# A change to a kernel

A Trainium2 kernel in Tile. Each change is traced through the code before it is run; then its result is given, and at the end why.

## The inputs

From the reference program:

~~~python
D_MODEL = 1024
BATCH = 1
SEQ = 512
DEPTH = 1
HEAD_DIM = 64
NSA_HEADS = 8
NSA_KV_HEADS = 2
SWA_HEADS = 8
SWA_KV_HEADS = 2
N_HEADS = NSA_HEADS + SWA_HEADS
MIX_WIDTH = N_HEADS * HEAD_DIM
CMP_LEN = 32
CMP_STRIDE = 16
CMP_HIDDEN = 128
SEL_LEN = 64
N_SEL = 16
NSA_WINDOW = 512
NSA_Q_BLOCK = 64
SWA_WINDOW = 128
SWA_Q_BLOCK = 128
D_FF = 2816
CONV_W = 3
PLE_DIM = 256
RMS_EPS = 1e-6
NEG_INF = -1e30
FORCE_BONUS = 1e6
NSA_Q_W = NSA_HEADS * HEAD_DIM
NSA_KV_W = NSA_KV_HEADS * HEAD_DIM
NSA_GATE_W = 3 * NSA_HEADS
SWA_Q_W = SWA_HEADS * HEAD_DIM
SWA_KV_W = SWA_KV_HEADS * HEAD_DIM
IN_SPLITS = [NSA_Q_W] + [NSA_KV_W] * 6 + [NSA_GATE_W, SWA_Q_W, SWA_KV_W, SWA_KV_W]
IN_WIDTH = sum(IN_SPLITS)
IN_SPLIT_POINTS = [int(v) for v in np.cumsum(IN_SPLITS)[:-1]]
kernel_name = 'hybrid_nsa_swa_sink_convffn_block'
_drawn_inputs = setup_inputs
def setup_inputs(seed: int = 0) -> dict:
    key = jax.random.key(seed)
    ks = jax.random.split(key, 24)
    f32 = jnp.float32
    L = DEPTH
    def nrm(k, shape, scale):
        return jax.random.normal(k, shape, f32) * scale
    def gain(k):
        return 1.0 + 0.02 * jax.random.normal(k, (L, D_MODEL), f32)
    return {
        'x': nrm(ks[0], (BATCH, SEQ, D_MODEL), 1.0),
        'p': nrm(ks[1], (DEPTH, BATCH, SEQ, PLE_DIM), 1.0),
        'attn_pre_g': gain(ks[2]),
        'w_in': nrm(ks[3], (L, D_MODEL, IN_WIDTH), D_MODEL ** -0.5),
        'cmp_pe_k': nrm(ks[4], (L, CMP_LEN, HEAD_DIM), 0.02),
        'cmp_w1_k': nrm(ks[5], (L, CMP_LEN * HEAD_DIM, CMP_HIDDEN), (CMP_LEN * HEAD_DIM) ** -0.5),
        'cmp_w2_k': nrm(ks[6], (L, CMP_HIDDEN, HEAD_DIM), CMP_HIDDEN ** -0.5),
        'cmp_pe_v': nrm(ks[7], (L, CMP_LEN, HEAD_DIM), 0.02),
        'cmp_w1_v': nrm(ks[8], (L, CMP_LEN * HEAD_DIM, CMP_HIDDEN), (CMP_LEN * HEAD_DIM) ** -0.5),
        'cmp_w2_v': nrm(ks[9], (L, CMP_HIDDEN, HEAD_DIM), CMP_HIDDEN ** -0.5),
        'sinks': nrm(ks[10], (L, SWA_HEADS), 1.0),
        'w_o': nrm(ks[11], (L, MIX_WIDTH, D_MODEL), MIX_WIDTH ** -0.5),
        'attn_post_g': gain(ks[12]),
        'mlp_pre_g': gain(ks[13]),
        'w_gate_up': nrm(ks[14], (L, D_MODEL, 2 * D_FF), D_MODEL ** -0.5),
        'conv_w': nrm(ks[15], (L, CONV_W, D_FF), CONV_W ** -0.5),
        'conv_b': nrm(ks[16], (L, D_FF), 0.01),
        'w_down': nrm(ks[17], (L, D_FF, D_MODEL), D_FF ** -0.5),
        'mlp_post_g': gain(ks[18]),
        'w_ple': nrm(ks[19], (L, PLE_DIM, D_MODEL), PLE_DIM ** -0.5),
        'w_ple_gate': nrm(ks[20], (L, D_MODEL, D_MODEL), D_MODEL ** -0.5),
    }
def setup_inputs(seed=0):
    import zlib
    import numpy as np
    out = dict(_drawn_inputs(seed))
    spreads = {}
    factors = {'cmp_pe_k': 8.0,
     'cmp_pe_v': 6.058,
     'attn_post_g': 3.629,
     'mlp_pre_g': 3.42,
     'conv_b': 23.411,
     'mlp_post_g': 18.652}
    for name, (base, spread) in spreads.items():
        noise = np.random.default_rng([zlib.crc32(name.encode()), seed]).standard_normal(out[name].shape)
        drawn = base * np.exp(spread * noise) if base else spread * noise
        out[name] = __import__('jax').numpy.asarray(drawn.astype(out[name].dtype))
    for name, factor in factors.items():
        out[name] = (out[name] * factor).astype(out[name].dtype)
    return out
~~~

## The kernel

This version passes the check below. Parts that the changes do not touch are left out, as marked.

~~~python
from bisect import insort
from contextlib import contextmanager
import numpy as np
import concourse.bass as bass
import concourse.tile as tile
from concourse import mybir
F32 = mybir.dt.float32
F32R = mybir.dt.float32r
I32 = mybir.dt.int32
AF = mybir.ActivationFunctionType
ALU = mybir.AluOpType
P = 128
T = 512
D = 1024
KC = D // P
NFF = 22
NQT = T // P
HD = 64
NCMP = 32
EPS = 1e-6
BIG = 1e34
SLOPES = [float(np.float32(2.0 ** (-(h + 1) / 2.0))) for h in range(16)]
C_GPRE, C_GPOST, C_GMLP, C_GMPOST = 0, 8, 16, 24
C_CW = 32
C_CB = C_CW + 3 * NFF
C_SINK = C_CB + NFF
C_PEK = C_SINK + 8
C_PEV = C_PEK + 16
NCOL = C_PEV + 16
URGENT = -100000
# ... lines 31 to 36 stand in the diff
DIRECT = 3
NB = 4
H = T // 2
HALF = [slice(h * H, (h + 1) * H) for h in range(2)]
TCARGS = dict(schedule_with_timeline_sim=True)
WARM = 9
EARLY = 5
PAIRS = 2
THIRD = (NCMP + 2 * T) // 3
UNITS = 3
SHIFT = {("l", 4): 0.88, ("pe2", 2): -4.0, ("v", 4): 1.95, ("oe", 3): -1.52, ("e", 3): 1.52, ("s", 4): -0.33,
         ("pm", 2): 1.91, ("pn", 2): -0.47, ("g", 4): 1.14, ("oh", 2): 0.97, ("fe", 3): 0.12, ("rc", 3): -1.18,
         ("gc", 2): 1.04, ("m", 4): 0.11, ("n", 4): -2.1}
ORDER = [(k, g, qt) for k in "ns" for g in range(2) for qt in (3, 0, 2, 1)]
PLE_PS = ["mm", "s", "mm", "s", "mm", "s", "o", "s"]
ETAG = ["pt", "u", "u", "u"]
LATE_PS = ["mm", "s", "mm", "s", "s", "mm", "s", "s"]
CYC = ["s", "o", "t", "t", "s", "mm", "s", "mm"]
class Plan:
    LAG = 0.17
    LAGPE = 0.33
    def __init__(self, rooms):
        self.rooms = rooms
        self.ops = {}
        self.users = {}
        self.busy = {p: [] for p in rooms}
    def held(self, room, token):
        self.users[token] = set()
        self.busy[room].append(token)
    def add(self, name, eng, us, rank, f, after=(), take=(), use=(), land=0.0, beside=None):
        assert name not in self.ops, name
        if rank < 100:
            rank += SHIFT.get((name[0], len(name)), 0.0)
        self.ops[name] = (eng, us, rank, f, [a for a in after if a], list(take), land, beside)
        for _, token in take:
            self.users.setdefault(token, set()).add(name)
        for token in use:
            self.users.setdefault(token, set()).add(name)
    def order(self, free):
        ops, done, out, rel = self.ops, {}, [], {}
        todo, uses, then, since, left = {}, {}, {}, {}, {}
        open_ = {t: set(u) for t, u in self.users.items()}
        for t, u in self.users.items():
            for n in u:
                uses.setdefault(n, []).append(t)
        for name, op in ops.items():
            after = set(op[4])
            left[name], since[name] = len(after), 0.0
            for a in after:
                assert a in ops, (name, a)
                then.setdefault(a, []).append(name)
        rank = lambda n: ops[n][2]
        for name in sorted(ops, key=rank):
            if not left[name]:
                todo.setdefault(ops[name][0], []).append(name)
        never = 1e9
        def ready(name):
            t, take = since[name], ops[name][5]
            for room in {r for r, _ in take}:
                k = sum(r == room for r, _ in take)
                ends = sorted(rel.get(x, never) for x in self.busy[room])
# ... lines 98 to 101 left out
        while len(out) < len(ops):
            best = None
            for eng, names in todo.items():
                pick, f = None, free.get(eng, 0.0)
                for name in names:
                    r = ready(name)
                    if r >= never:
                        continue
# ... lines 110 to 116 left out
            assert best, {e: n[:3] for e, n in todo.items()}
            t, name, eng = best
            op = ops[name]
            todo[eng].remove(name)
# ... lines 121 to 124 left out
            out.append((t, name))
            for room, token in op[5]:
                self.busy[room] = [x for x in self.busy[room] if rel.get(x, never) > t] + [token]
            for token in uses.get(name, ()):
                open_[token].discard(name)
                if not open_[token]:
                    rel[token] = max(done[u] + (self.LAGPE if ops[u][0] == "PE" else self.LAG) for u in self.users[token])
            for n in then.get(name, ()):
# ... lines 133 to 135 left out
                if not left[n]:
                    insort(todo.setdefault(e, []), n, key=rank)
        self.done = done
        return out
    def emit(self, **free):
        for _, name in self.order(free):
            self.ops[name][3]()
class Block:
    def __init__(self, tc, io, ctx):
        self.tc = tc
        self.nc = tc.nc
        self.io = io
        en = ctx.enter_context
        self.cp = en(tc.tile_pool(name="const", bufs=1))
        self.up = en(tc.tile_pool(name="u", bufs=1))
        self.wrp = en(tc.tile_pool(name="wr", bufs=2))
        self.rp = en(tc.tile_pool(name="rb", bufs=2))
        self.sp = en(tc.tile_pool(name="s", bufs=4))
        self.tp = en(tc.tile_pool(name="tiny", bufs=2))
        self.dp = en(tc.tile_pool(name="away", bufs=1, space=bass.MemoryType.DRAM))
        self.pp = en(tc.tile_pool(name="ps", bufs=1, space=bass.MemoryType.PSUM))
        self.n = 0
        self.ordered = False
# ... lines 159 to 164 left out
        keep = tc.cur_priority
# ... lines 166 to 169 left out
    def nm(self, s):
        self.n += 1
        return f"{self.phase}_{s}_{self.n}"
    def u(self, shape, dtype=F32, tag="u"):
        return self.up.tile(shape, dtype, tag=tag, name=self.nm("u"), bufs=SLOTS[tag])
    def s(self, shape, dtype=F32, tag="s"):
        return self.sp.tile(shape, dtype, tag=tag, name=self.nm("s"), bufs={"s": 4, "as": 2}[tag])
    def tiny(self, shape, tag, dtype=F32, bufs=2):
        return self.tp.tile(shape, dtype, tag=tag, name=self.nm(tag), bufs=bufs)
    def ps(self, tag):
        bufs = {"mm": 2, "s": 3, "t": 2, "o": 1}[tag]
        return self.pp.tile([P, T], F32, tag=tag, name=self.nm("ps" + tag), bufs=bufs)
    ROT = ["mm", "s", "t", "mm", "s", "t", "s", "o"]
    def weight(self, src, n=1024, hi_by="act", lo="dve", tag="wh", early=False, keep=False):
        nc = self.nc
        raw = self.raw(src, n) if not early else src
        tags = tag if isinstance(tag, tuple) else (tag, tag)
        hi, lw = (self.up.tile([P, n], F32R, tag=t, name=self.nm("wh"), bufs=SLOTS[t]) for t in tags)
        if hi_by == "act":
            h = nc.scalar.activation(hi, raw, AF.Copy)
        else:
            h = nc.vector.tensor_copy(hi, raw)
        eng = nc.vector if lo == "dve" else nc.gpsimd
        l = eng.tensor_sub(lw, raw, hi.bitcast(F32))
        if keep:
            self.tc.keep_in_program_order(h)
            self.tc.keep_in_program_order(l)
        return hi, lw
    def raw(self, src, n=1024, tag="wr"):
        t = (self.wrp.tile([P, n], F32, tag="wr", name=self.nm("wr")) if tag == "wr" else self.u([P, n], F32, tag))
        self.nc.sync.dma_start(t, src)
        return t
    def mm3(self, ps, wt, off, x, start, stop, keep=False):
        mm = self.nc.tensor.matmul
        hi = wt[0][:, off : off + P]
        lo = wt[1][:, off : off + P]
        r = mm(ps, hi, x[:, 0, :], start=start, stop=False)
        if keep or self.ordered:
            self.tc.keep_in_program_order(r)
        mm(ps, lo, x[:, 0, :], start=False, stop=False)
        mm(ps, hi, x[:, 1, :], start=False, stop=stop)
    def gemm_steps(self, ps, wt, xs, start=True, stop=True):
# ... lines 212 to 215 left out
    def gemm(self, *a, **k):
        for _ in self.gemm_steps(*a, **k):
            pass
    def rstd(self, acc, cname, copy=True):
# ... lines 220 to 222 left out
    def rstd_col(self, acc, cname, tag="t"):
        nc = self.nc
        ps = self.ps(tag)
        n = acc.shape[1] // P
        for tb in range(n):
            r = nc.tensor.matmul(ps[:, tb : tb + 1], acc[:, tb * P : (tb + 1) * P], self.ones, start=True, stop=True)
            if tb == 0:
                self.tc.keep_in_program_order(r)
        v = self.tiny([P, n], "rv")
        nc.vector.tensor_scalar(v, ps[:, 0:n], 1.0 / D, EPS, op0=ALU.mult, op1=ALU.add)
        y = self.cp.tile([P, n], F32, name=cname + "c")
        nc.gpsimd.tensor_tensor(y, v, self.mhalf[:, 0:n], op=ALU.pow)
        return y
# ... lines 236 to 247 left out
    def square_acc(self, acc, src, first, last=False, eng=None):
        nc = self.nc
        if first:
            nc.scalar.activation(acc, src, AF.Square)
        else:
            sq = self.s([P, src.shape[1]])
            nc.scalar.activation(sq, src, AF.Square)
            (eng or (nc.vector if last else nc.gpsimd)).tensor_add(acc, acc, sq)
# ... lines 256 to 269 left out
        warm = self.ps("mm")
# ... lines 271 to 307 left out
    def load_x(self):
# ... lines 309 to 312 left out
        acc = self.s([P, T])
        keep = self.tc.keep_in_program_order
        raws = []
        for c in range(KC):
# ... lines 317 to 320 left out
            wr = self.u([P, 408])
            keep(nc.sync.dma_start(wr, self.io["wv"][c]))
            raws.append((xt, wr))
        def squares(c):
            if c == 0:
                keep(nc.scalar.activation(acc, raws[0][0], AF.Square))
            else:
                sq = self.s([P, T])
                keep(nc.scalar.activation(sq, raws[c][0], AF.Square))
                keep(nc.vector.tensor_add(acc, acc, sq))
        for c, (xt, wr) in enumerate(raws):
# ... lines 332 to 349 left out
    def v_natural(self):
# ... lines 351 to 365 left out
        self.gate = self.cp.tile([P, NQT, 24], F32, name="gate")
# ... lines 367 to 380 left out
    def proj(self, wt, f=None):
        nc = self.nc
        ps = self.ps("mm")
# ... lines 384 to 408 left out
    def compress_in(self, w, c_pe):
# ... lines 410 to 412 left out
        wt = self.weight(w)
        ps = self.ps("mm")
# ... lines 415 to 419 left out
        for g in range(2):
            gs = slice(g * 64, g * 64 + 64)
# ... lines 422 to 425 left out
        xs = self.u([P, 2, T], F32R, "pt")
# ... lines 427 to 432 left out
    def compress(self, hi, lo, w1):
# ... lines 434 to 438 left out
        for half in range(2):
            w1t = self.weight(w1[half], early=True)
            for cc in range(4):
                c = half * 4 + cc
                wh, wl = (w[:, cc * 256 : cc * 256 + 256] for w in w1t)
# ... lines 444 to 449 left out
    def compress_hidden(self, rs):
# ... lines 451 to 453 left out
        pt = self.ps("t")
# ... lines 455 to 467 left out
        self.ordered = True
        for _ in self.proj_q(self.proj_weight(f), f):
            pass
        self.ordered = False
# ... lines 472 to 502 left out
    def scale_rows(self, ap, col, gate=1.0):
        self.tc.keep_in_program_order(self.nc.gpsimd.tensor_scalar(ap, ap, col, gate, op0=ALU.mult, op1=ALU.mult))
    def score(self, o, lhs, kh, kl):
        keep = self.tc.keep_in_program_order
        keep(self.nc.tensor.matmul(o, lhs, kh, start=True, stop=False))
        keep(self.nc.tensor.matmul(o, lhs, kl, start=False, stop=True))
    def soft(self, dst, src, bias, slope, first, out):
        self.tc.keep_in_program_order(self.nc.vector.tensor_tensor_reduce(
            dst, src, bias, op0=ALU.add, op1=ALU.min, scale=slope, scalar=first, accum_out=out))
    def exp(self, p, nm, sm):
        self.tc.keep_in_program_order(self.nc.scalar.activation(p, p, AF.Exp, bias=nm, scale=-1.0, accum_out=sm))
    def plan_units(self, plan, qready):
        nc, a = self.nc, plan.add
        keep = self.tc.keep_in_program_order
# ... lines 517 to 519 left out
        units = ORDER
        self.mixt = [None] * 4
        group = [[] for _ in range(4)]
        for i, (kind, g, qt) in enumerate(units):
# ... lines 524 to 544 left out
            def begin(f, phase=phase):
# ... lines 546 to 550 left out
            if kind == "n":
# ... lines 552 to 558 left out
                for r in range(4):
                    x = S + r / 4
                    f = 2 * g + r // 2
                    def scores(r, b, seg, u=u, kh=kh, kl=kl, f=f, qt=qt, first=tile_p, small=small):
# ... lines 563 to 566 left out
                        ps = u["ps", r, b] = self.ps("s")
                        k0, w, m = seg
                        if m == 1:
                            ks = [t.rearrange("p a n -> p (a n)")[:, k0 : k0 + w] for t in (kh, kl)]
                            o = ps[:, :w]
                        else:
                            ks = [t[:, :, k0 : k0 + w] for t in (kh, kl)]
# ... lines 574 to 587 left out
                    for b, pieces in enumerate(where):
                        d0 = 0
                        for e, (sb, c0, w) in enumerate(pieces):
                            last = e == len(pieces) - 1
# ... lines 592 to 633 left out
                blocks = [(b, kb) for b in range(2) for kb in range(qt + 1)] + [(2, 0)]
            else:
# ... lines 636 to 649 left out
                            u["ps", r // 2] = self.ps("s")
# ... lines 651 to 670 left out
                blocks = [(0, b) for b in range(n // P)]
            nb = len(blocks)
            u["left"] = 2 * nb - (kind == "n")
            for j, (b, kb) in enumerate(blocks):
# ... lines 675 to 680 left out
                def turn(j=j, b=b, kb=kb, u=u, per=per, kind=kind):
                    pt = u["pt", j] = self.ps("t")
# ... lines 683 to 685 left out
                    for r in range(4):
                        if kind == "s":
                            src = u["pk", 0][:, r, kb * P : (kb + 1) * P]
                        else:
                            src = u["pk", r // per][:, r % per, b, kb * P : (kb + 1) * P]
                        keep(nc.tensor.transpose(pt[:, r * P : (r + 1) * P], src, self.ident))
                def high(j=j, u=u):
                    t = u["t", j] = self.u([P, 2, T], F32R, "pt")
                    keep(nc.scalar.activation(t[:, 0, :], u["pt", j], AF.Copy))
                def low(j=j, u=u):
                    t = u["t", j]
                    keep(nc.vector.tensor_sub(t[:, 1, :], u["pt", j], t[:, 0, :].bitcast(F32)))
# ... lines 698 to 711 left out
                    keep(nc.vector.tensor_sub(place(r, True, t), u["pt", j][32 * r : 32 * r + 32, :P], place(r, False, t).bitcast(F32)))
# ... lines 713 to 736 left out
            products = [n for n in plan.ops if n[0] == "v" and n[1] == i]
# ... lines 738 to 745 left out
                keep(nc.vector.tensor_add(u["of"][e * 64 : e * 64 + 64], pr[:, :, e, :], ur[:, :, e, :]))
# ... lines 747 to 752 left out
                keep(nc.gpsimd.tensor_sub(d[1], u["of"], d[0].bitcast(F32)))
# ... lines 754 to 766 left out
    def plan_projections(self, plan, order, due, given):
        nc, io, a = self.nc, self.io, plan.add
        keep = self.tc.keep_in_program_order
        ready = {}
        for n, f in enumerate(order):
            z = {"w": given.get(f)}
            rank = 1000 + 10 * n
            def load(f=f, z=z):
                z["raw"] = self.wrp.tile([P, D], F32, tag="wr", name=self.nm("wr"))
                keep(nc.sync.dma_start(z["raw"], io["win"][f]))
            def high(z=z):
                z["w"] = [self.u([P, D], F32R, "wh") for _ in range(2)]
                keep(nc.scalar.activation(z["w"][0], z["raw"], AF.Copy))
            def low(z=z):
                keep(nc.gpsimd.tensor_sub(z["w"][1], z["raw"], z["w"][0].bitcast(F32)))
# ... lines 782 to 784 left out
                    z["ps"] = self.ps("mm")
                self.mm3(z["ps"], z["w"], c * P, self.xg[c], c == 0, c == KC - 1, keep=True)
            def finish(part, f=f, z=z):
                self.phase = "fill"
                if part == 0:
                    z["v"] = self.s([P, T])
                    if f == 8:
                        keep(nc.vector.tensor_mul(z["v"], z["ps"], self.r1b))
                    else:
                        keep(nc.vector.scalar_tensor_tensor(z["v"], z["ps"], self.qscale[:, f : f + 1], self.r1b,
                                                            op0=ALU.mult, op1=ALU.mult))
                elif part == 1:
                    z["t"] = self.u([P, 2, T], F32R, "tt")
                    keep(nc.scalar.activation(z["t"][:, 0, :], z["v"], AF.Copy))
                else:
                    keep(nc.gpsimd.tensor_sub(z["t"][:, 1, :], z["v"], z["t"][:, 0, :].bitcast(F32)))
            def move(m, f=f, z=z):
                t = z["t"]
                if f == 8:
                    g, part, half = m // 4, m // 2 % 2, m % 2
                    d, x = self.ks[part][half * 64 : half * 64 + 64, g, :], t[g * 64 : g * 64 + 64, part, :]
                else:
                    if m == 0:
                        self.q[f] = self.u([P, 2, T], F32R)
                    half, part = ((0, 0), (0, 1), (1, 1), (1, 0))[m]
# ... lines 810 to 820 left out
            for c in range(KC):
                last = c == KC - 1
# ... lines 823 to 834 left out
    def plan_out(self, plan, mixed):
        nc, io, a = self.nc, self.io, plan.add
        keep = self.tc.keep_in_program_order
        self.mo = []
        self.x1 = []
        z = {}
        def load(c, half):
            t = z["raw", c, half] = self.wrp.tile([P, 4 * P], F32, tag="wr", name=self.nm("wr"))
            keep(nc.sync.dma_start(t, io["wo"][c][:, half * 4 * P : half * 4 * P + 4 * P]))
        def high(c, half, tag):
            t = z["w", c, half] = [self.u([P, 4 * P], F32R, tag) for _ in range(2)]
            keep(nc.scalar.activation(t[0], z["raw", c, half], AF.Copy))
        def low(c, half, eng):
            hi, lo = z["w", c, half]
            keep(eng.tensor_sub(lo, z["raw", c, half], hi.bitcast(F32)))
# ... lines 850 to 852 left out
                z["ps", c, first] = self.ps(tag)
# ... lines 854 to 859 left out
        def out(c, first):
            if first == 0 and c % 2 == 0:
                self.mo.append(self.u([P, 2, T]))
            m = self.mo[c // 2][:, c % 2, :]
            if first == 0:
                keep(nc.scalar.activation(m, z["ps", c, 0], AF.Copy))
            else:
                keep(nc.vector.tensor_add(m, m, z["ps", c, first]))
# ... lines 868 to 872 left out
            keep((nc.vector if c > 5 else nc.gpsimd).tensor_add(z["sq", 0], z["sq", 0], z["sq", c]))
        for c in range(KC):
            for half in range(2):
# ... lines 876 to 879 left out
                wt = [("owt", c, half, i) for i in range(2)]
# ... lines 881 to 885 left out
                for ks in groups:
                    first, last = ks[0], ks[-1]
# ... lines 888 to 905 left out
    def plan_norm(self, plan, z):
        nc, io, a = self.nc, self.io, plan.add
        keep = self.tc.keep_in_program_order
        mm = nc.tensor.matmul
        phase = "r2"
        at = slice
# ... lines 912 to 916 left out
        def load(key, src, room):
            t = self.wrp.tile([P, D], F32, tag="wr", name=self.nm("wr")) if room == "wr" else self.u([P, D], F32, room)
            z["raw", key] = t
            if len(src.shape) == 3:
                t = t.rearrange("p (a t) -> p a t", a=2)
            keep(nc.sync.dma_start(t, src))
        def high(key, tags):
            z["w", key] = [self.u([P, D], F32R, t) for t in tags]
            keep(nc.scalar.activation(z["w", key][0], z["raw", key], AF.Copy))
        def low(key, eng):
            keep(eng.tensor_sub(z["w", key][1], z["raw", key], z["w", key][0].bitcast(F32)))
# ... lines 928 to 932 left out
        for n, (key, src, room, tags, rank) in enumerate(parts):
            early = room == "u"
# ... lines 935 to 939 left out
        def back(j):
            self.x1.append(self.u([P, 2, T], F32, "p"))
            keep(nc.sync.dma_start(self.x1[j], io["xT"][:, 2 * j : 2 * j + 2, :]))
# ... lines 943 to 946 left out
        def ple(i):
            ps = z["ple", i] = self.ps(PLE_PS[i])
            wh, wl = z["w", f"ple{i // 4}"]
# ... lines 950 to 1004 left out
        def last():
            self.acc3 = self.s([P, T])
            keep(nc.vector.tensor_add(self.acc3, self.mo[0][:, 0, :], self.mo[0][:, 1, :]))
        def products(c, part):
            if c == 0 and part == 0:
                self.pss = [self.ps(t) for t in ("s", "mm", "s", "mm")]
            x = self.h2[c][:, part, :]
            for i, ps in enumerate(self.pss):
                for k in range(2 - part):
                    keep(mm(ps, z["w", f"up{i}"][k][:, c * P : c * P + P], x, start=c + part + k == 0, stop=c == KC - 1 and part == 1))
# ... lines 1015 to 1035 left out
    def attention(self):
        io = self.io
# ... lines 1038 to 1044 left out
        self.kn = [[self.u([P, 2, NCMP + T], F32R, "kn") for i in range(2)] for g in range(2)]
# ... lines 1046 to 1058 left out
        self.ks = [self.u([P, 2, T], F32R) for _ in range(2)]
        plan = Plan({"p": 6, "P": 3, "ps": 3, "pt": 2, "po": 1, "mm": 2, "wr": 2, "wh": 6, "tt": 2, "s": 4, "as": 2, "un": UNITS, "u": 26, "kn": 4, "pair": PAIRS})
# ... lines 1061 to 1073 left out
        for i, (kind, _, qt) in enumerate(ORDER):
# ... lines 1075 to 1087 left out
        plan.emit(PE=0.0, SP=-8.0, DVE=2.0, ACT=1.0, POOL=-1.0)
    def norm_half(self, h, r, g, mo, x1, hs):
        nc = self.nc
        keep = self.tc.keep_in_program_order
# ... lines 1092 to 1110 left out
    def back(self, d, tag):
        t = self.u(list(d.shape), F32, tag)
        self.nc.sync.dma_start(t, d)
        return t
# ... lines 1115 to 1148 left out
    def token_sums(self):
        nc = self.nc
        Q = KC // 2
# ... lines 1152 to 1154 left out
        for p in range(Q):
# ... lines 1156 to 1165 left out
            tiles = [self.u([P, 2, T], F32R) for _ in range(4)]
# ... lines 1167 to 1173 left out
        self.x1 = [self.away(x) for x in self.x1]
    def up_rest(self, pending):
        nc, io = self.nc, self.io
        self.phase = "strassen"
        keep = self.tc.keep_in_program_order
        mm = nc.tensor.matmul
        vec, act = nc.vector, nc.scalar
        Q, W = KC // 2, D // 2
        sub, add = vec.tensor_sub, vec.tensor_add
        plan = []
        at = lambda t, f: plan.append((t, len(plan), f))
        start, base = {}, 0.0
        js = range(NPLAIN, NFF)
# ... lines 1187 to 1189 left out
        w, st = {}, {}
        def bank():
            self.nps += 1
            return self.ps(CYC[(self.nps - 1) % 8])
        def load(j):
            w[j] = x = {"m": []}
            for i in range(2):
                t = self.u([P, D], F32, "tt") if i else self.wrp.tile([P, D], F32, tag="wr", name=self.nm("wr"))
                keep(nc.sync.dma_start(t, io["gu"][2 * j + i]))
                x["m"].append(t)
        def high(j, k, src, tags):
            hi, lo = (self.u([P, D], F32R, t) for t in tags)
            w[j][k] = (hi, lo, src)
            keep(act.activation(hi, src, AF.Copy))
        def low(j, k):
            hi, lo, src = w[j][k]
            keep(sub(lo, src, hi.bitcast(F32)))
        def sums(j, n):
            m0, m1 = w[j]["m"]
            if n == 0:
                w[j]["s13"] = self.u([P, D], F32, "pt")
                keep(add(w[j]["s13"][:, :W], m1[:, :W], m1[:, W:]))
            s13 = w[j]["s13"]
            if n == 1:
                w[j]["s24"] = self.u([P, D], F32, "tt")
                keep(sub(w[j]["s24"][:, :W], s13[:, :W], m0[:, :W]))
            if n == 2:
                keep(sub(w[j]["s24"][:, W:], m0[:, W:], w[j]["s24"][:, :W]))
            if n == 3:
                keep(sub(s13[:, W:], m0[:, :W], m1[:, :W]))
# ... lines 1220 to 1225 left out
        def product(j, n):
# ... lines 1227 to 1231 left out
            if k < 3:
                hi, lo = (t[:, i * W : i * W + W] for t in w[j][k][:2])
# ... lines 1234 to 1236 left out
            for p in range(Q):
                x = self.ht[p][b]
                o = slice(p * P, p * P + P)
                r = mm(ps, hi[:, o], x[:, 0, :], start=fresh and p == 0, stop=False, skip_group_check=not fresh)
                if p == 0:
                    keep(r)
                mm(ps, lo[:, o], x[:, 0, :], start=False, stop=False, skip_group_check=not fresh)
                mm(ps, hi[:, o], x[:, 1, :], start=False, stop=p == Q - 1, skip_group_check=not fresh)
        def evict(j, n):
            z = st[j]
            a = self.am[j % 2]
            if n == 0:
                z["s"] = self.sp.tile([P, H], F32, tag="s1", name=self.nm("s1"), bufs=2)
                keep(act.activation(z["s"], z["p"][0], AF.Copy))
                z["e"] = self.s([P, 2, H], tag="as")
            if n in (1, 3):
                keep(act.activation(z["e"][:, n // 2, :], z["p"][0], AF.Copy))
            if n == 2:
                keep(add(a[:, 2 : 2 + H], z["s"], z["p"][1]))
            if n == 4:
                keep(add(z["e"][:, 1, :], z["e"][:, 1, :], z["p"][2]))
            if n == 6:
                keep(add(a[:, 2 + H :], z["e"][:, 0, :], z["p"][2]))
        def plain(j, i):
            ps = bank()
            st[j]["p"].append(ps)
            self.ordered = True
            self.gemm(ps, w[j][i][:2], self.hn)
            self.ordered = False
        def conv(j, n):
            a, z = self.am[j % 2], st[j]
# ... lines 1268 to 1271 left out
            elif n < 3:
                keep(vec.scalar_tensor_tensor(z["c"], a[:, 2 - n : T + 2 - n], wk(2 - n), z["c"], op0=ALU.mult,
                                              op1=ALU.add))
            else:
                keep(act.activation(z["c"], z["c"], AF.Gelu_apprx_tanh))
        def finish(j):
            z = st[j]
            y = self.y_room(j)
            if j in SEVEN:
                for i, u in enumerate((z["p"][0], z["e"][:, 1, :])):
                    t = slice(i * H, i * H + H)
                    keep(vec.tensor_mul(y[:, t], z["c"][:, t], u))
            else:
                keep(vec.tensor_mul(y, z["p"][1], z["c"]))
        G = 1.44
        j = NPLAIN - 1
        st[j] = {"p": pending}
        at(-5.2, lambda j=j: keep(vec.tensor_mul(self.am[j % 2][:, 2:], pending[0], self.r3)))
        at(-4.6, lambda j=j: conv(j, 0))
        at(-4.0, lambda j=j: conv(j, 1))
        at(-3.35, lambda j=j: conv(j, 2))
        at(-2.7, lambda j=j: conv(j, 3))
        at(-2.0, lambda j=j: nc.gpsimd.tensor_mul(st[j]["c"], st[j]["c"], self.r3))
        at(0.3, lambda j=j: finish(j))
        for j in js:
            b = start[j] - (10.5 if j == NPLAIN else start[j] - start[j - 1])
            t = start[j]
            at(b - 7.0, lambda j=j: load(j))
            st[j] = {"p": []}
            if j in SEVEN:
                at(b - 1.0, lambda j=j: sums(j, 0))
                at(b - 0.4, lambda j=j: sums(j, 1))
                at(b + 0.2, lambda j=j: sums(j, 2))
                at(b + 0.8, lambda j=j: sums(j, 3))
                at(b + 0.4, lambda j=j: high(j, 0, w[j]["m"][0], ("wh", "wh")))
                at(b + 1.4, lambda j=j: low(j, 0))
                at(b + 1.85, lambda j=j: last_high(j))
                at(b + 2.55, lambda j=j: last_low(j))
                at(b + 2.9, lambda j=j: high(j, 1, w[j]["s24"], ("p", "p")))
                at(b + 3.95, lambda j=j: low(j, 1))
                at(b + 4.7, lambda j=j: high(j, 2, w[j]["s13"], ("p", "pt")))
                at(b + 6.75, lambda j=j: low(j, 2))
                late = G if j - 1 in SEVEN else 0.0
                end = 7 if j + 1 in SEVEN else 6
                for n in range(7):
                    s = t + G * (0, 1, 2, 3, 4, 5, 0)[n] + (late if n in (1, 2, 3, 4, 5) else 0.0)
                    if n == 6:
                        s = start.get(j + 1, base) + (G if j + 1 in SEVEN else -0.01)
                    at(s, lambda j=j, n=n: product(j, n))
                    at(s + G + (-0.02 if n == 0 and late == 0.0 else 0.2), lambda j=j, n=n: evict(j, n))
                at(s + G + 0.95, lambda j=j: conv(j, 0))
                at(s + G + 2.2, lambda j=j: conv(j, 1))
                at(s + G + 2.85, lambda j=j: conv(j, 2))
                at(s + G + 3.5, lambda j=j: conv(j, 3))
                at(s + G + 5.0, lambda j=j: finish(j))
            else:
                for i in range(2):
                    at(b + 2.0 + 3 * i, lambda j=j, i=i: high(j, i, w[j]["m"][i], ("wh", "wh") if i else ("p", "p")))
                    at(b + 3.0 + 3 * i, lambda j=j, i=i: low(j, i))
                    at(t + 5.44 * i, lambda j=j, i=i: plain(j, i))
                at(t + 5.64, lambda j=j: keep(act.activation(self.am[j % 2][:, 2:], st[j]["p"][0], AF.Copy)))
                at(t + 6.2, lambda j=j: conv(j, 0))
                at(t + 6.8, lambda j=j: conv(j, 1))
                at(t + 7.45, lambda j=j: conv(j, 2))
                at(t + 8.1, lambda j=j: conv(j, 3))
                at(t + 11.1, lambda j=j: finish(j))
        for t, _, f in sorted(plan, key=lambda x: x[:2]):
            f()
    def mlp_up(self):
        self.phase = "mlpup"
        nc, io = self.nc, self.io
        am = self.u([P, 2, T + 2], F32, "kn")
# ... lines 1344 to 1347 left out
        ROT = self.ROT
        pss = self.pss
        raws = []
        for i in range(2):
            raws.append(self.u([P, D], F32, "p"))
            self.load_late(raws[i], io["gu"][NB + 2 + i])
        ahead = [self.weight(io["gu"][NB + i], keep=True) for i in range(2)]
        ahead += [self.weight(r, early=True) for r in raws]
        y3 = self.rstd_col(self.acc3, "r3")
        tiles = [(j, i) for j in range(NB // 2, NPLAIN) for i in range(2)]
        self.yf = []
        pp = {}
        sums = self.token_sums()
        for n, (j, i) in enumerate(tiles):
            wt = ahead.pop(0) if ahead else self.weight(io["gu"][2 * j + i])
            ps = self.ps(CYC[n % 8])
            self.ordered = n < 4
            self.gemm(ps, wt, self.h2)
            self.ordered = False
            pp[j, i] = ps
            if n == 0:
                self.r3 = self.rstd_row(y3, "r3")
                for k in range(NB // 2):
                    self.mlp_tile(k, pss[2 * k], pss[2 * k + 1])
            if i == 1 and j < NPLAIN - 1:
                self.mlp_tile(j, pp[j, 0], pp[j, 1])
            if i == 1 and j >= NPLAIN - 5:
                next(sums, None)
        self.nps = len(tiles)
        self.up_rest([pp[j, i] for i in range(2)])
        self.phase = "mlpup"
        for j in range(DIRECT, NFF):
            self.split_y(j, self.yf[(j - DIRECT) // 2][:, (j - DIRECT) % 2, :])
    def mlp_down(self):
# ... lines 1382 to 1436 stand in the diff
        run(first, 2)
        self.gate_half(0, range(3, 5))
        r = self.rstd_row(y, "r4b", copy=False, tag="o")
        run(first, 2)
        second = self.norm_half(1, r, C_GMPOST, yo, self.x1, self.x2)
        run(second, KC + 1)
        self.gate_half(0, range(5, KC))
        self.gate_half(1, range(KC))
    def gate_half(self, h, cs):
        for k in cs:
            for i in range(NB):
                self.mm3(self.pss[i][:, HALF[h]], self.pgw[i], k * P, self.x2[k][:, :, HALF[h]], k == 0, k == KC - 1,
                         keep=True)
    def ple_gate(self):
        self.phase = "plegate"
        nc, io = self.nc, self.io
        ahead = {c: self.weight(io["wpg"][c], keep=True) for c in (NB, NB + 1)}
        for c in range(KC):
            if c < NB:
                ps = self.pss[c]
            else:
                wt = ahead.get(c) or self.weight(io["wpg"][c])
                ps = self.ps(self.ROT[(c + 1) % 8])
                self.gemm(ps, wt, self.x2)
            s = self.s([P, T])
            nc.scalar.activation(s, ps, AF.Sigmoid)
            nc.vector.tensor_mul(s, s, self.e[c // 2][:, c % 2, :])
            o = self.s([P, T])
            nc.vector.tensor_add(o, s, self.x1[c // 2][:, c % 2, :])
# ... lines 1466 to 1469 left out
        self.tc.cur_priority = LATE
        self.mlp_up()
        self.mlp_down()
        self.ple_gate()
def build(tc, io):
    from contextlib import ExitStack
    with ExitStack() as ctx:
        Block(tc, io, ctx).run()
def tiles(w):
    k, f = w.shape
    return np.ascontiguousarray(w.reshape(k // P, P, f // P, P).transpose(2, 1, 0, 3).reshape(f // P, P, k))
def layout(a):
    x = a["x"][0]
    w = a["w_in"][0]
    chunked = lambda m: np.ascontiguousarray(m.T.reshape(-1, P, T).transpose(1, 0, 2))
    colmat = lambda v: v.reshape(-1, P).T
    pe = lambda p: p.reshape(2, KC, P).transpose(2, 1, 0).reshape(P, 16)
    cols = np.concatenate([
        colmat(a["attn_pre_g"][0]), colmat(a["attn_post_g"][0]), colmat(a["mlp_pre_g"][0]), colmat(a["mlp_post_g"][0]),
        a["conv_w"][0].reshape(3, NFF, P).transpose(2, 1, 0).reshape(P, 3 * NFF), colmat(a["conv_b"][0]),
        np.broadcast_to(a["sinks"][0], (P, 8)), pe(a["cmp_pe_k"][0]), pe(a["cmp_pe_v"][0]),
    ], axis=1)
    win = tiles(np.concatenate([w[:, 0:512], w[:, 1304:1816], w[:, 1816:1944], w[:, 768:896], w[:, 1024:1152],
                                w[:, 512:640], w[:, 640:768]], axis=1))
    wv = np.concatenate([w[:, 896:1024], w[:, 1152:1280], w[:, 1944:2072], w[:, 1280:1304]], axis=1)
# ... lines 1495 to 1507 stand in the diff
    import concourse.bacc as _bacc
    from concourse.bass_utils import run_bass_kernel_spmd as _run
    data = layout({k: np.asarray(v) for k, v in inputs.items()})
    nc = _bacc.Bacc("TRN2", target_bir_lowering=False, num_devices=1, dynamic_dma_scratch_size=1024)
    arrays, io = {}, {}
    for name, a in data.items():
        arrays[f"in_{name}_dram"] = a
        io[name] = nc.dram_tensor(f"in_{name}_dram", a.shape, mybir.dt.from_np(a.dtype), kind="ExternalInput").ap()
    io["out"] = nc.dram_tensor("out_0_dram", (D, T), F32, kind="ExternalOutput").ap()
    with tile.TileContext(nc, **TCARGS) as tc:
        build(tc, io)
    r = _run(nc, [arrays], core_ids=[0])
    return np.ascontiguousarray(r.results[0]["out_0_dram"].T)[None]
~~~

## The check

Each version is built for the chip and then run in the instruction-level simulator with its race detector on. The run must end, and the outputs must be finite and agree with the reference within bounds. A version can fail by a data race, a semaphore race, a deadlock, NaN or inf, wrong values, a read of memory that it has not written, or a refusal by the build. The simulator fills memory that was never written with NaN and refuses most reads of bytes that still belong to an earlier tile. Tile gives a tile its slot at its first write; tiles of one tag take their slots in the order in which the code first writes them, while other ready work may be reordered; a deadlock over slots is found when the kernel is built. The race detector takes semaphore waits and drains, with what follows from them, as order. Queue order serves between TensorE's matmuls and transposes, except in the row-tile case below; on another engine it does not order a compute instruction's write after an earlier compute instruction's read, whatever the distance. It also counts as data races, when nothing orders them, two engines on one PSUM bank and 32-partition quadrant, reads included; two matmuls from different row tiles of one tiling mode into one bank and quadrant; and two Pool instructions in which different Q7 cores both read or both write the same 16 partitions, the cores being counted from each operand's start partition. A wait on an engine's compute instruction covers its earlier compute instructions. Most reads of SBUF or PSUM bytes last written under another tensor's name are refused, padding included.

## Change 1, to the kernel above

~~~diff
--- before.py
+++ after.py
@@ -31,6 +31,8 @@
 FILL = 100000
 LATE = 200000
 SLOTS = {"u": 26, "kn": 4, "p": 6, "pt": 3, "tt": 2, "wh": 6}
+TTAG = ["p"] * 4 + ["kn", "tt", "pt"] + ["u"] * 5
+PLAIN = [0, 1, 2, *range(15, NFF)]
 YTAG = ["kn"] * 3 + ["tt"] + ["p"] * 2 + ["pt"] * 2 + ["u"] * 14
 NPLAIN = 8
 SEVEN = range(9, NFF)
@@ -1382,55 +1384,222 @@
         self.phase = "mlpdown"
         nc, io = self.nc, self.io
         acc = self.s([P, T])
-        yo = [self.u([P, 2, T]) for _ in range(4)]
+        yo = [self.u([P, 2, T])]
         ks = [range(0, 8), range(8, 16), range(16, NFF)]
         self.pgw = []
-        for c in range(KC):
-            m = yo[c // 2][:, c % 2, :]
-            wts = []
-            if c < KC - 1:
-                ps = self.ps(self.ROT[c % 8])
-                for k in ks:
-                    wt = self.weight(io["down"][c][:, k.start * P : k.stop * P], len(k) * P)
-                    self.gemm(ps, wt, [self.y[j] for j in k], k.start == 0, k.stop == NFF)
-                if c == 3:
-                    self.x1 = [self.back(x, "p") for x in self.x1]
-                    self.e = [self.back(x, t) for x, t in zip(self.e, ("pt", "u", "u", "u"))]
-                if 2 <= c < 5:
-                    self.pgw.append(self.weight(io["wpg"][c - 2], tag=("u", "u", ("kn", "tt"))[c - 2]))
-                nc.vector.tensor_copy(m, ps)
-                self.square_acc(acc, m, c == 0)
-        c = KC - 1
+        for c in range(2):
+            m = yo[0][:, c, :]
+            ps = self.ps("tt"[c])
+            for k in ks:
+                wt = self.weight(io["down"][c][:, k.start * P : k.stop * P], len(k) * P)
+                self.gemm(ps, wt, [self.y[j] for j in k], k.start == 0, k.stop == NFF)
+            nc.vector.tensor_copy(m, ps)
+            self.square_acc(acc, m, c == 0)
+        self.down_pairs(acc, yo)
+    def down_pairs(self, acc, yo):
+        nc, io = self.nc, self.io
         keep = self.tc.keep_in_program_order
-        wts = [self.weight(io["down"][c][:, k.start * P : k.stop * P], len(k) * P) for k in ks]
-        raw = self.raw(io["wpg"][3])
-        def last(h, js, ps):
+        mm = nc.tensor.matmul
+        vec, act = nc.vector, nc.scalar
+        sub, add = vec.tensor_sub, vec.tensor_add
+        W = 2 * P
+        G, X = 14 * 0.36, 15 * 0.227
+        plan = []
+        at = lambda t, f: plan.append((t, len(plan), f))
+        plain = [self.y[j] for j in PLAIN]
+        yt, w, st = {}, {}, [{} for _ in range(3)]
+        halves = lambda x: x.rearrange("p (a t) -> p a t", a=2)
+        def token(t, n):
+            if n == 0:
+                b = self.yf[t].rearrange("p a (b t) -> p (a b) t", b=2)
+                x = self.u([P, 4, H], F32)
+                keep(sub(x[:, 0:2, :], b[:, 1:4:2, :], b[:, 0:2, :]))
+                keep(sub(x[:, 2, :], b[:, 3, :], x[:, 0, :]))
+                keep(sub(x[:, 3, :], b[:, 2, :], x[:, 2, :]))
+                yt[t] = [x]
+                return
+            i = n - 1
+            d = self.u([P, 2, T], F32R, TTAG[2 * t + i])
+            v = yt[t][0][:, 2 * i : 2 * i + 2, :].rearrange("p a t -> p (a t)")
+            keep(act.activation(d[:, 0, :], v, AF.Copy))
+            keep(sub(d[:, 1, :], v, d[:, 0, :].bitcast(F32)))
+            yt[t].append(d)
+            if i == 1:
+                tiles = [self.y[DIRECT + 2 * t + i] for i in range(2)] + yt[t][1:]
+                yt[t] = [x[:, :, i * H : i * H + H] for x in tiles for i in range(2)]
+        def load(u, src, n=D):
+            w[u] = {"raw": self.wrp.tile([P, n], F32, tag="wr", name=self.nm("wr"))}
+            keep(nc.sync.dma_start(w[u]["raw"], src))
+        def high(u, key="raw", n=D, tags=("wh", "wh")):
+            z = w[u]
+            z[key, 0], z[key, 1] = (self.u([P, n], F32R, t) for t in tags)
+            keep(act.activation(z[key, 0], z[key][:, :n], AF.Copy))
+        def low(u, key="raw", n=D):
+            z = w[u]
+            keep(sub(z[key, 1], z[key][:, :n], z[key, 0].bitcast(F32)))
+        def sums(u, n):
+            z = w[u]
+            a = [z["raw"][:, i * W : i * W + W] for i in range(4)]
+            if n == 0:
+                z["sum"] = self.u([P, D], F32)
+            q = [z["sum"][:, i * W : i * W + W] for i in range(4)]
+            if n == 0:
+                keep(add(q[0], a[3], a[2]))
+            if n == 1:
+                keep(sub(q[1], q[0], a[0]))
+            if n == 2:
+                keep(sub(q[2], a[0], a[3]))
+            if n == 3:
+                keep(sub(q[3], a[1], q[1]))
+        def products(c, g, part):
+            z = w[c, g]
+            if g == 0 and part == 0:
+                st[c]["z"] = [self.ps(t) for t in (["t", "t", "mm", "mm"] if c == 2 else "ssso")]
+            key = ("raw", "sum")[part]
+            todo = (((0, 0, 2, 0), (1, 2, 0, 0), (2, 7, 1, 0)), ((1, 6, 2, 1), (2, 5, 3, 0), (0, 4, 1, 1), (3, 3, 0, 1)))[part]
+            for i, b, bank, half in todo:
+                o = st[c]["z"][bank][:, HALF[half]]
+                for k in range(2):
+                    x = yt[2 * g + k][b]
+                    m = slice(i * W + k * P, i * W + k * P + P)
+                    keep(mm(o, z[key, 0][:, m], x[:, 0, :], start=g + k + half == 0, stop=False, skip_group_check=True))
+                    mm(o, z[key, 1][:, m], x[:, 0, :], start=False, stop=False, skip_group_check=True)
+                    mm(o, z[key, 0][:, m], x[:, 1, :], start=False, stop=g == 2 and k == 1, skip_group_check=True)
+        def rest(c, i, k):
+            z = st[c]
+            if k == 0:
+                z["x", i] = self.ps("mm")
+            self.ordered = True
+            wt = w[c, "x", i, k]
+            for n in range(5):
+                self.mm3(z["x", i], (wt["raw", 0], wt["raw", 1]), n * P, plain[5 * k + n], k + n == 0, k + n == 5)
+            self.ordered = False
+        def blocks(c, n):
+            z = st[c]["z"]
+            if n == 0:
+                while len(yo) <= c + 1:
+                    yo.append(self.u([P, 2, T]))
+                st[c]["q"] = self.s([P, T])
+                st[c]["s"] = self.sp.tile([P, H], F32, tag="s1", name=self.nm("s1"), bufs=2)
+                keep(act.activation(st[c]["s"], z[2][:, :H], AF.Copy))
+                keep(act.activation(st[c]["q"][:, :H], z[2][:, :H], AF.Copy))
+            m, q, s = yo[c + 1], st[c]["q"], st[c]["s"]
+            if n == 1:
+                keep(add(s, s, z[2][:, H:]))
+                keep(add(q[:, H:], s, z[1][:, H:]))
+            if n == 2:
+                keep(add(s, s, z[3][:, :H]))
+                keep(add(m[:, 0, :], q, z[0]))
+            if n == 3:
+                keep(add(halves(m[:, 1, :]), s[:, None, :].broadcast_to([P, 2, H]), halves(z[1])))
+        def finish(c, i):
+            m = yo[c + 1][:, i, :]
+            keep(add(m, m, st[c]["x", i]))
+            sq = self.s([P, T])
+            keep(act.activation(sq, m, AF.Square))
+            keep(nc.gpsimd.tensor_add(acc, acc, sq))
+        units, t = [], 0.0
+        xs = lambda c: [(c, "x", i, k) for i in range(2) for k in range(2)]
+        gs = lambda c: [(c, g, part) for g in range(3) for part in range(2)]
+        for u in xs(0) + gs(0) + xs(1) + gs(1) + gs(2) + xs(2):
+            units.append((u, t))
+            t += X if u[1] == "x" else G * (3 / 7, 4 / 7)[u[2]]
+        when = dict(units)
+        begin = [t for _, t in units]
+        for n, (u, t) in enumerate(units):
+            b = begin[n - 2] if n > 1 else -8.0 + 3.0 * n
+            early = min(b - 5.5, t - 9.0)
+            if u[1] == "x":
+                at(early, lambda u=u: load(u, io["dnx"][u[0]][u[2]][u[3]], 5 * P))
+                tags = ("p", "p") if u == (2, "x", 1, 1) else ("wh", "wh")
+                at(b + 0.3, lambda u=u, tags=tags: high(u, "raw", 5 * P, tags))
+                at(b + 0.9, lambda u=u: low(u, "raw", 5 * P))
+                if u[0] < 2:
+                    at(t, lambda u=u: rest(u[0], u[2], u[3]))
+                    if u[3] == 1:
+                        c, i = u[0], u[2]
+                        at(max(t + X + 0.2, when[c, 2, 1] + G * 4 / 7 + 2.0 + i), lambda c=c, i=i: finish(c, i))
+                continue
+            c, g, part = u
+            v = (c, g)
+            if part == 0:
+                at(early, lambda v=v: load(v, io["dn2"][v[0]][v[1]]))
+                at(b + 0.3, lambda v=v: high(v, "raw", 3 * W))
+                at(b + 1.0, lambda v=v: low(v, "raw", 3 * W))
+                for i in range(4):
+                    at(b + 1.2 + 0.01 * i, lambda v=v, i=i: sums(v, i))
+            else:
+                at(b + 0.3, lambda v=v: high(v, "sum"))
+                at(b + 1.25, lambda v=v: low(v, "sum"))
+            at(t, lambda u=u: products(*u))
+            if g == 2 and part == 1:
+                for i in range(4):
+                    at(t + G * 4 / 7 + 0.2 + 0.4 * i, lambda c=c, i=i: blocks(c, i))
+        for t in range(6):
+            for n in range(3):
+                at(-10.0 + 3.0 * t + 0.8 * n, lambda t=t, n=n: token(t, n))
+        def fetch(n):
+            if n < 4:
+                self.x1[n] = self.back(self.x1[n], "p")
+            else:
+                self.e[n - 4] = self.back(self.e[n - 4], ("pt", "u", "u", "u")[n - 4])
+        z = when[2, 0, 0]
+        for n in range(8):
+            at(z + G + 0.5 + 1.5 * n, lambda n=n: fetch(n))
+        def gate(n, k):
+            u = ("g", n)
+            if k == 0:
+                load(u, io["wpg"][n])
+            if k == 1:
+                high(u, tags=(("u", "u"), ("u", "u"), ("kn", "tt"), ("wh", "wh"))[n])
+            if k == 2:
+                low(u)
+                self.pgw.append((w[u]["raw", 0], w[u]["raw", 1]))
+        x = when[2, "x", 0, 0]
+        for n in range(3):
+            at(x + 0.5 + 3 * n, lambda n=n: gate(n, 0))
+            at(x + 6.0 + 2.5 * n, lambda n=n: gate(n, 1))
+            at(x + 7.0 + 2.5 * n, lambda n=n: gate(n, 2))
+        for t, _, f in sorted(plan, key=lambda x: x[:2]):
+            f()
+        c = 2
+        load(("g", 3), io["wpg"][3])
+        def last(h, i, ps, js=range(10)):
             for j in js:
-                self.mm3(ps, wts[j // 8], j % 8 * P, self.y[j][:, :, HALF[h]], j == 0, j == NFF - 1, keep=True)
-        def out(h, ps):
-            m = yo[c // 2][:, c % 2, HALF[h]]
+                wt = w[2, "x", i, j // 5]
+                self.mm3(ps, (wt["raw", 0], wt["raw", 1]), j % 5 * P, plain[j][:, :, HALF[h]], j == 0, j == 9, keep=True)
+        def out(h, i, ps):
+            m = yo[c + 1][:, i, HALF[h]]
+            keep(add(m, m, ps))
             sq = self.s([P, H])
-            keep(nc.scalar.activation(sq, ps, AF.Square))
-            keep(nc.vector.tensor_copy(m, ps))
+            keep(act.activation(sq, m, AF.Square))
             a = acc[:, HALF[h]]
-            keep(nc.vector.tensor_add(a, a, sq))
-            return a
-        ps0, ps1 = (self.ps(t)[:, HALF[h]] for h, t in enumerate(("s", "mm")))
-        last(0, range(NFF), ps0)
-        a0 = out(0, ps0)
-        last(1, range(5), ps1)
-        y = self.rstd_col(a0, "r4a")
-        last(1, range(5, 10), ps1)
+            return lambda: keep(add(a, a, sq))
+        p00, p01, p10, p11 = (self.ps(t)[:, HALF[h]] for t, h in (("s", 0), ("s", 0), ("s", 1), ("o", 1)))
+        last(0, 0, p00)
+        f0 = out(0, 0, p00)
+        last(0, 1, p01)
+        f1 = out(0, 1, p01)
+        f0()
+        f1()
+        last(1, 0, p10, range(5))
+        y = self.rstd_col(acc[:, HALF[0]], "r4a")
+        last(1, 0, p10, range(5, 10))
+        f0 = out(1, 0, p10)
         r = self.rstd_row(y, "r4a", copy=False)
-        self.pgw.append(self.weight(raw, early=True, keep=True))
-        last(1, range(10, NFF), ps1)
+        gate(3, 1)
+        gate(3, 2)
+        last(1, 1, p11)
         self.phase = "norm"
         self.x2 = []
         run = lambda gen, n: [next(gen, None) for _ in range(n)]
         first = self.norm_half(0, r, C_GMPOST, yo, self.x1, self.x2)
         run(first, 4)
-        a1 = out(1, ps1)
-        self.pss = [self.ps(t) for t in ("s", "s", "s", "mm")]
+        f1 = out(1, 1, p11)
+        f0()
+        f1()
+        a1 = acc[:, HALF[1]]
+        self.pss = [self.ps(t) for t in ("s", "s", "mm", "mm")]
         run(first, 1)
         self.gate_half(0, range(0, 3))
         y = self.rstd_col(a1, "r4b")
@@ -1495,13 +1664,20 @@
     wv = wv.reshape(KC, P, 408)
     w1 = lambda m: m.reshape(2, 2, 4, P, P).transpose(1, 3, 2, 0, 4).reshape(2, P, 1024)
     gu = tiles(a["w_gate_up"][0])
+    down = tiles(a["w_down"][0]).reshape(KC, P, NFF, P)
+    pairs = down[2:].reshape(3, 2, P, NFF, P)
+    cut = pairs[:, :, :, DIRECT : DIRECT + 12].reshape(3, 2, P, 3, 2, 2, P)
+    dn2 = np.stack([cut[:, 0, :, :, :, 0], cut[:, 0, :, :, :, 1], cut[:, 1, :, :, :, 1], cut[:, 1, :, :, :, 0]], axis=3)
+    dn2 = dn2.transpose(0, 2, 1, 3, 4, 5).reshape(3, 3, P, 8 * P)
+    dnx = pairs[:, :, :, PLAIN].reshape(3, 2, P, 2, 5 * P).transpose(0, 1, 3, 2, 4)
     gu = np.stack([gu[:NFF], gu[NFF:]], axis=1).reshape(2 * NFF, P, D)
     wple = tiles(a["w_ple"][0]).reshape(2, 4, P, 256).transpose(0, 2, 1, 3).reshape(2, P, 1024)
     k2, v2 = a["cmp_w2_k"][0], a["cmp_w2_v"][0]
     r = {
         "xT": chunked(x), "pT": chunked(a["p"][0, 0]), "cols": cols, "win": win, "wv": wv,
         "w1k": w1(a["cmp_w1_k"][0]), "w1v": w1(a["cmp_w1_v"][0]), "w2": np.concatenate([k2, k2, v2], axis=1),
-        "wo": tiles(a["w_o"][0]), "gu": gu, "down": tiles(a["w_down"][0]), "wple": wple, "wpg": tiles(a["w_ple_gate"][0]),
+        "wo": tiles(a["w_o"][0]), "gu": gu, "down": down[:2].reshape(2, P, NFF * P), "dn2": dn2, "dnx": dnx,
+        "wple": wple, "wpg": tiles(a["w_ple_gate"][0]),
     }
     return {k: np.ascontiguousarray(v) for k, v in r.items()}
 def kernel(**inputs):
~~~

### Trace

1. The diff, hunk by hunk.
- Hunk 1 adds `TTAG` (12 tags: p×4, kn, tt, pt, u×5) and `PLAIN = [0,1,2,15..21]` (10 chunks).
- Hunk 2a cuts `mlp_down` to output chunks 0 and 1, uses PSUM tag "t" twice and one `yo` tile, and removes the `back` and `pgw` loads.
- Hunk 2b adds `down_pairs`, with `token` (yf sums, tags u and TTAG), `load/high/low/sums` (wr, wh, u), `products` (four banks, halves of 256 columns), `rest` ("mm"), `blocks`, `finish`, `fetch`, `gate` and a timed plan.
- Hunk 2c rewrites the tail: banks s,s,s,o; `pss` becomes s,s,mm,mm.
- Hunk 3 adds `dn2`, `dnx` and cuts `down` to two chunks.

2. Is the Strassen algebra right? `raw` quarters follow the `np.stack`: a0=A11 (out0, e0), a1=A12 (out0, e1), a2=A22 (out1, e1), a3=A21 (out1, e0). Here k selects pair t=2g+k, that is chunks 3+2t and 4+2t.
- Sums: q0=A21+A22=S1, q1=S1−A11=S2, q2=A11−A21=S3, q3=A12−S2=S4.
- In `token`, b is ordered B11,B12,B21,B22. `x[:,0:2] = b[1:4:2] − b[0:2]` gives x0=B12−B11=T1 and x1=B22−B12=T3. Then x2=B22−T1=T2 and x3=B21−T2=−T4.
- `yf[t]` holds chunks DIRECT+2t and DIRECT+2t+1, as the `split_y` loop indexes it. The final `yt[t]` list is B11,B12,B21,B22,T1,T3,T2,−T4.
- Part 0: A11·B11=P1 goes to z2 half 0, A12·B21=P2 to z0 half 0, A22·(−T4)=−P4 to z1 half 0.
- Part 1: S2·T2=P6 goes to z2 half 1, S3·T3=P7 to z3 half 0, S1·T1=P5 to z1 half 1, S4·B22=P3 to z0 half 1.
- `blocks`: s=P1+P6=U2 and q=[P1, U2+P5]; m0=q+z0=[P1+P2, U2+P5+P3]. Then s=U2+P7 and m1=[s−P4, s+P5]. These are the Winograd C11, C12, C21, C22. Chunks 3..14 are covered here and `PLAIN` covers the other ten. The algebra holds.

3. Do two groups in one bank spoil each other? `start=g + k + half == 0`. At g=0, k=0 start is set on z2, z0 and z1 half 0 in part 0, and on z3 half 0 in part 1. Half 1 of z2, z1 and z0 opens without start. The Trainium skill, PSUM — Partial Sum Buffer, states that the first flag clears the bits of the whole bank, and that a later group on disjoint columns then overwrites; it warns that a second first flag breaks this. Each bank gets exactly one start, issued before its half 1, and z3 half 1 is never read. The bits are correct.

4. Where does `rest` set its flags? The line is `self.mm3(..., plain[5 * k + n], k + n == 0, k + n == 5)`. With k in {0,1} and n in 0..4: start only at (0,0). At (0,4) the sum is 4, at (1,3) it is 4, at (1,4) it is 5. Stop falls on the tenth term only. The weight slice n·P of `dnx[c][i][k]` matches `PLAIN[5k+n]`, so this is right.

5. In `products`, `stop=g == 2 and k == 1` is set for each half separately: half 0 of z0–z2 has it in (2,0), half 1 in (2,1). The same skill page says the last flag has no effect on the bits. `skip_group_check=True` is on all three matmuls, so the group check is off here.

6. PSUM slots (mm 2, s 3, t 2, o 1), with X=3.405 and G=5.04.
- Times: xs(0) 0–13.62, gs(0) to 28.74, xs(1) to 42.36, gs(1) to 57.48, gs(2) to 72.6, xs(2) from 72.6.
- `rest(0)` takes mm twice, at 0 and 6.81. `finish(0,i)` sits at 28.74+2+i = 30.74 and 31.74.
- `rest(1,0,0)` at 28.74 needs an mm slot, freed by `finish(0,0)`. That needs `blocks(0)` (28.94–30.14), which needs only gs(0), earlier on PE. VectorE work emitted between 28.74 and 30.74 is `low` of unit (1,x,1,0) at 29.64, which needs a wh slot (step 7).
- gs(1) takes s,s,s,o at 42.36; `blocks(0)` has freed them.
- gs(2) takes t,t,mm,mm at 57.48. Both mm slots are held by x(1,i) until `finish(1,i)` at 59.48 and 60.48. z2 is mm and is the first write of part 0, so PE stalls until `finish(1,0)`, which follows `blocks(1)` at 57.68–58.88 and depends only on gs(1). z3 is first written in part 1 at 59.64.
- The tail takes s,s,s,o after `blocks(1)`. `pss` takes s after `out`, and mm after `blocks(2)`. No PSUM cycle appears by itself.

7. Does wh (6 slots, three pairs) close a cycle with those stalls? Unit n is prepared at begin[n−2]+0.3, while n−2 runs and n−1 is ready: three pairs, needing n−3 released.
- At 29.04 the high of unit 12 needs unit 9, (0,2,1), done. That is PE work ahead of the stall.
- At 57.78 the high of unit 22 needs unit 19, (1,2,1), which is also ahead of the stall. Its `low` and `sums` at 58.48–58.71 precede `finish(1,0)`. `sums` writes a u tile; the previous one was freed by the `low` of (2,0,"sum"), emitted earlier.
- At 59.94 the high of unit 23 needs unit 20, which runs after `finish(1,0)` at 59.48. `finish(1,1)` at 60.48 comes before that `low` at 60.89 on VectorE. Only its Square waits behind the high on ScalarE, and the add has already read the mm bank.
- xs(2) is consumed only in the tail: units 26–28 take the three wh pairs as units 23–25 finish, and unit 29 uses ("p","p"). `gate(3,1)` takes wh after `last(1,0,...)` has finished both i=0 pairs. The rotation fits exactly.

8. Tag p (6 slots). `YTAG` holds two, TTAG four for t=0 and 1: six. `y_room` and `split_y` are left out; read by index, y4 and y5 are the p tiles. The t=0,1 tiles and y4, y5 are last read in gs(2), g=0, ending at 62.52; `fetch(0)` is at 57.48+5.04+0.5=63.02. Four `x1` tiles plus unit 29's pair give six again. kn: y0–y2 plus TTAG[4] (t=2, g=1), freed at 67.56, before `gate(2,1)` at 83.6. tt: y3 plus TTAG[5], also free by then. pt: y6, y7 plus TTAG[6], freed before `fetch(4)` at 69.02. All three are exactly full, and need `am` (kn) and the earlier users released, which end in `up_rest`.

9. Tag u (26). Live at the start: 14 y tiles, `yo[0]`, and whichever `yf` tiles sit in u; the tag of `yf` is in lines left out. Each `token(t,0)` takes one u and is the last new reader of `yf[t]`; x is freed by `token(t,2)`. After all tokens: 14 + 5 TTAG + yo (up to 4) + one sum = 24. In gs(2) the seven y chunks and TTAG tiles leave as e (3) and pgw (4) arrive. The peak with `yf` cannot be formed from the printed lines.

10. Operands and first reads. Each add in `blocks`, `finish` and `out` has one PSUM input. In `finish` GpSimd touches only `acc` and `sq` in SBUF. In `blocks(c,0)` ScalarE reads z2, then VectorE reads z2 half 1 after waiting on `s`; the second ScalarE copy into `q` reads the same bank, and the builder's bank tracker serializes two engines within one tensor. `q` is fully written, half at n=0 and half at n=1, before n=2. `high(v,"raw",3*W)` covers quarters 0–2, the only ones part 0 reads. `yo[c+1]` is written by `blocks` before `finish` and `out`. Tag s: acc, q and two sq fit four slots. The removed `back` and `pgw` loads reappear as `fetch` and `gate`, in order 0..3.

11. Weighing. The algebra, flags and first writes close on printed lines. What remains possible is a slot deadlock on u, whose peak rests on unseen tags, or extra rounding from Strassen, small since the sums are formed in fp32 and split hi/lo. The riskiest new access is half 1 of z0–z2 written without start, closed by `start=g + k + half == 0` giving one start per bank first. The forecast is a pass, with deadlock the next likeliest.

Verdict before the run: it passes the check (chance of passing: 66 in 100).

### Result

The version passed the check.

## Why change 1 passed

A near version deadlocked:

~~~text
DeadlockException: Deadlock detected!
Tile mlpdown_wr_1217_6647 (needed by I-6648, InstDMACopy from kernel.py::1432) is waiting for a slot of tag 'wr' of pool 'wr' (bufs=2); all of that tag's slots are held by mlpdown_wr_1207_6622, mlpdown_wr_1215_6637.
Tile mlpdown_u_1218_6649 (needed by I-6651, InstActivation from kernel.py::1436) is waiting for a slot of tag 'wh' of pool 'u' (bufs=6); all of that tag's slots are held by mlpdown_u_1202_6589, mlpdown_u_1203_6590, mlpdown_u_1205_6619, mlpdown_u_1206_6620, mlpdown_u_1213_6634, mlpdown_u_1214_6635.
If the tiles on a line above must be live at the same time, raise bufs= for their tag or give some of them another tag.
[cut]
~~~

From that version to this one:

~~~diff
--- before.py
+++ after.py
@@ -1463,5 +1463,5 @@
                     x = yt[2 * g + k][b]
                     m = slice(i * W + k * P, i * W + k * P + P)
-                    keep(mm(o, z[key, 0][:, m], x[:, 0, :], start=g + k == 0, stop=False, skip_group_check=True))
+                    keep(mm(o, z[key, 0][:, m], x[:, 0, :], start=g + k + half == 0, stop=False, skip_group_check=True))
                     mm(o, z[key, 1][:, m], x[:, 0, :], start=False, stop=False, skip_group_check=True)
                     mm(o, z[key, 0][:, m], x[:, 1, :], start=False, stop=g == 2 and k == 1, skip_group_check=True)
@@ -1512,5 +1512,6 @@
             if u[1] == "x":
                 at(early, lambda u=u: load(u, io["dnx"][u[0]][u[2]][u[3]], 5 * P))
-                at(b + 0.3, lambda u=u: high(u, "raw", 5 * P))
+                tags = ("p", "p") if u == (2, "x", 1, 1) else ("wh", "wh")
+                at(b + 0.3, lambda u=u, tags=tags: high(u, "raw", 5 * P, tags))
                 at(b + 0.9, lambda u=u: low(u, "raw", 5 * P))
                 if u[0] < 2:
~~~

The tightest place is tag wh: `SLOTS` gives 6 slots, three hi/lo pairs. The four units of `xs(2)` are prepared inside the plan, but `rest` runs only `if u[0] < 2`, so their first readers are the `last(...)` calls emitted after the whole plan. Four wh pairs would need 8 slots. The line `tags = ("p", "p") if u == (2, "x", 1, 1) else ("wh", "wh")` moves the fourth pair to p, which then holds four `x1` tiles and two more: 6 of 6.

The near version lacks that line. Its message shows a ScalarE write waiting for wh with six holders, and a DMA waiting for wr with two. The message does not name units, but the tile numbers follow the plan's order: 1202/1203, 1205/1206 and 1213/1214 are the pairs of units 26 to 28, 1207 is the raw tile of unit 29, 1215 and 1217 are the loads of `gate(0,0)` and `gate(1,0)`, and 1218 is the hi tile of unit 29. The other line that differs, the `start` flag, takes and frees no slot. The waiting write is `high` of (2,"x",1,1), and the holders are the other three `xs(2)` pairs. Each of the three is read again by a `last(1,...)` call, and those matmuls are kept in program order after `last(0, 1, p01)`, which reads the pair that the stuck `high` has to write. The wr wait follows, because each of the two raw tiles that hold the slots is freed only by its `high` and `low`.

The rule comes from the code and the message: tiles of one tag that must be live together cannot exceed `bufs`. The deadlock was found at build, so no program existed.

On a chip. No chip run of this version is shown, and a pass in the simulator leaves that open.

The trace in hindsight. Step 7 decided it: units 26–28 fill the three wh pairs and unit 29 takes ("p","p"), with step 8 counting p at six. The times and slot counts of the steps hold. Step 10 overstates one point: the adds of `sq` into `acc` in `finish` and `out` have no PSUM input, so the true statement is at most one. Step 8 rested on `y_room` and `split_y`, which are left out, and step 9 on the unseen tag of `yf`. Steps 6 and 7 did not follow wr. The result settles these open points and the doubts of step 11: tag u, wr and the full tags build without a cycle, and the Strassen rounding is within bounds in the simulator. Step 11 named the start flags as the riskiest place, while the near run failed on wh.

To carry over. When a change prepares weight tiles inside a timed plan but moves their matmuls to code emitted after the plan, count those tiles per tag against `bufs` if each is read again after a matmul that needs the last of them, since they must then be live together.
